# A change to a kernel

A Trainium2 kernel in Tile. Each change is traced through the code before it is run; then its result is given, and at the end why.

## The inputs

From the reference program:

~~~python
D_MODEL = 1024
BATCH = 1
SEQ = 256
DEPTH = 2
HEAD_DIM = 64
A_HEADS = 6
A_WIDTH = A_HEADS * HEAD_DIM
B_Q_HEADS = 6
B_KV_HEADS = 2
B_WIDTH = B_Q_HEADS * HEAD_DIM
B_KV_WIDTH = B_KV_HEADS * HEAD_DIM
C_HEADS = 4
C_WIDTH = C_HEADS * HEAD_DIM
D_MIX = A_WIDTH + B_WIDTH + C_WIDTH
IN_SPLITS = (3 * A_WIDTH, A_WIDTH, 2 * A_HEADS, 2 * A_HEADS,
             B_WIDTH, B_KV_WIDTH, B_KV_WIDTH,
             2 * C_WIDTH, C_WIDTH, C_WIDTH, C_WIDTH)
D_IN = sum(IN_SPLITS)
CONV_K = 5
GDN_CHUNK = 64
HGRN_CHUNK = 64
Q_BLOCK = 128
GRID_W = 64
ROPE_AXIS_DIM = HEAD_DIM // 2
ROPE_THETA = 10000.0
MEM_TOKENS = 256
X_HEADS = 4
X_HEAD_DIM = D_MODEL // X_HEADS
D_FF = 2816
N_EXPERTS = 8
TOP_K = 2
D_FF_EXPERT = 3584
MOE_BLOCK = 128
N_DENSE = (DEPTH + 1) // 2
N_MOE = DEPTH // 2
DN_ALPHA = (2 * DEPTH) ** 0.25
DN_BETA = (8 * DEPTH) ** -0.25
LN_EPS = 1e-5
RMS_EPS = 1e-6
kernel_name = 'hybrid_parallel_heads_deepnorm_encoder'
~~~

The reference program's inputs, by name, type and shape:

~~~text
x: float32 [1, 256, 1024]
mem: float32 [1, 256, 1024]
w_in: float32 [2, 1024, 3480]
conv_w: float32 [2, 5, 1152]
gdn_a_log: float32 [2, 2, 6]
gdn_dt_bias: float32 [2, 2, 6]
gdn_norm_w: float32 [2, 64]
q_norm_w: float32 [2, 64]
k_norm_w: float32 [2, 64]
hgrn_lb_logits: float32 [2, 256]
hgrn_norm_w: float32 [2, 64]
w_out: float32 [2, 1024, 1024]
ln1_g: float32 [2, 1024]
ln1_b: float32 [2, 1024]
xq: float32 [2, 1024, 1024]
xk: float32 [2, 1024, 1024]
xv: float32 [2, 1024, 1024]
xo: float32 [2, 1024, 1024]
ln2_g: float32 [2, 1024]
ln2_b: float32 [2, 1024]
ffn_wg: float32 [1, 1024, 2816]
ffn_wu: float32 [1, 1024, 2816]
ffn_wd: float32 [1, 2816, 1024]
moe_router: float32 [1, 1024, 8]
moe_wg: float32 [1, 8, 1024, 3584]
moe_wu: float32 [1, 8, 1024, 3584]
moe_wd: float32 [1, 8, 3584, 1024]
ln3_g: float32 [2, 1024]
ln3_b: float32 [2, 1024]
~~~

## The kernel

This version passes the check below. Parts that the changes do not touch are left out, as marked.

~~~python
import math
from collections import defaultdict
from contextlib import ExitStack, contextmanager
import numpy as np
import concourse.bass as bass
import concourse.tile as tile
from concourse import mybir
from concourse._compat import with_exitstack
F32 = mybir.dt.float32
F32R = mybir.dt.float32r
I32 = mybir.dt.int32
U32 = mybir.dt.uint32
AF = mybir.ActivationFunctionType
OP = mybir.AluOpType
AX = mybir.AxisListType
PSUM = bass.MemoryType.PSUM
P = 128
D = 1024
KT = D // P
S = 256
NH = S // P
L = 2
HD = 64
AH, AW = 6, 384
CH, CW = 4, 256
D_IN = 3480
D_FF = 2816
NE = 8
# ... lines 29 to 41 left out
NX = 1
HSB = 1
# ... lines 44 to 57 left out
HALF = P // 2
LEVELS = (16, 8, 4, 2, 1)
def _constants():
# ... lines 61 to 64 left out
    parts = {}
# ... lines 66 to 72 left out
    parts["iotas"] = np.tile(p[None, :], (P, 1))
    e = np.arange(NE)
    parts["lower"] = np.tile((e[None, :] < e[:, None])[None], (P, 1, 1))
# ... lines 76 to 107 left out
        parts[k] = parts.pop(k)
    cols, where = [], {}
    at = 0
# ... lines 111 to 116 left out
def _tiles():
# ... lines 118 to 121 left out
    def down(i, n):
        return [(i, k, 2, 0, D) for k in range(0, n // P, 2)]
# ... lines 124 to 142 left out
    for name, tiles in _tiles().items():
        at = 0
# ... lines 145 to 149 left out
def tile_encoder(ctx: ExitStack, tc: tile.TileContext, a: dict, out: bass.AP, cw: dict):
    nc = tc.nc
    V, A, G, T, SY = nc.vector, nc.scalar, nc.gpsimd, nc.tensor, nc.sync
# ... lines 153 to 155 left out
    psa = ctx.enter_context(tc.tile_pool(name="psa", bufs=3, space=PSUM))
    psf = ctx.enter_context(tc.tile_pool(name="psf", bufs=1, space=PSUM))
    psb = ctx.enter_context(tc.tile_pool(name="psb", bufs=4, space=PSUM))
# ... lines 159 to 161 left out
    turn = [0]
    pbank = lambda name: bank(psb, "pb", name)
    qbank = lambda name: bank(psa, "pa", name)
    fbank = lambda name: bank(psf, "pf", name)
    def abank(name):
        turn[0] = (turn[0] + 1) % 4
        return bank(psa, "pa", name) if turn[0] else bank(psf, "pf", name)
    ln_end, gate, pieces = [], [-GATED], [PM]
    raws, parts, halves, last_load = [], [], [], []
# ... lines 171 to 175 left out
    def weights(name, bufs=2, side="left", ring=parts):
        with tc.tile_pool(name="W" + name, bufs=bufs, side=side, reuse_waits="tile") as pool:
# ... lines 178 to 182 left out
    cmx = cst.enter_context(tc.tile_pool(name="cmx", bufs=1, reuse_waits="tile"))
# ... lines 184 to 189 left out
    ident = small("ident")
# ... lines 191 to 194 left out
    before = small("before")
# ... lines 196 to 213 left out
    rows = cmx.tile([P, L, 280], F32, name="rows")
# ... lines 215 to 254 left out
    def in_turn(i):
        e = i.ins.engine
        if e in pinned:
            tc.add_manual_dep(i.ins, pinned[e].ins.name, mybir.DependencyInfo(
                mybir.DependencyClass.NoSync, mybir.DependencyReason.DATA), reason="in_turn")
        pinned[e] = i
    def wload(name, i, k0, n0, c0, n1, late=(), whole=None):
        n = n0 * n1
        W = rotate(parts)
        raw = rotate(raws).tile([P, 2048], F32, name="wr")
        at = where[name, i, k0, n0, c0, n1]
# ... lines 266 to 272 left out
        with ExitStack() as es:
# ... lines 274 to 277 left out
            if whole and whole[0] is not None:
                es.enter_context(tc.If(whole[0]))
            for s in (slice(j, j + c) for j in range(0, n, c)):
                act_i = A.activation(h[:, s], raw[:, s], AF.Copy)
                if whole:
                    in_turn(act_i)
                s0, s1 = s.start, s.stop
                if s0 < g:
                    m = slice(s0, min(s1, g))
                    dve_i = V.tensor_sub(l[:, m], raw[:, m], R_(h[:, m]))
                    if whole:
                        in_turn(dve_i)
# ... lines 290 to 293 left out
        return (v(h), v(l), v(raw)) if whole is not None else (v(h), v(l))
    def wload_halves(name, i, k0, n0, c0, n1, cols):
        n = n0 * n1
        raw = rotate(raws).tile([P, 2048], F32, name="wr")
        at = where[name, i, k0, n0, c0, n1]
        SY.dma_start(raw[:, :n], a[name][at:at + P * n].rearrange("(p n) -> p n", p=P))
        raw = raw[:, :n].rearrange("p (a b) -> p a b", a=n0)
        for j in range(2):
            W = halves[0]
            src = raw[:, :, j * n1 // 2:(j + 1) * n1 // 2] if cols else raw[:, j * n0 // 2:(j + 1) * n0 // 2]
            m = n0 if cols else n0 // 2
            h, l = (W.tile([P, 1024], F32R, name=t)[:, :n // 2].rearrange("p (a b) -> p a b", a=m) for t in ("hh", "hl"))
            A.activation(h, src, AF.Copy)
# ... lines 307 to 309 left out
    def run(steps):
        for _ in steps:
            pass
    def together(*parts):
        done = [0.0] * len(parts)
        live = list(range(len(parts)))
        while live:
            i = min(live, key=lambda i: done[i])
            try:
                done[i] = next(parts[i])
            except StopIteration:
                live.remove(i)
    def later(gen, n):
        while True:
            with tc.high_priority(offset=-n):
                i = next(gen, None)
            if i is None:
# ... lines 327 to 332 left out
    def proj_feat_steps(name, i, c0, ncol, xh, xl, evac, bank_=None):
        for c in range(0, ncol, 256):
# ... lines 335 to 339 left out
            for f in range(w // P):
                if small:
                    wh, wl = next(small)
                ps = (bank_ or pbank)("ps_f")
# ... lines 344 to 350 left out
    def proj_tok_steps(name, i, c0, w, xh, xl, evac, banks=None):
        pss = [b("ps_t") for b in banks or (pbank, pbank)]
# ... lines 353 to 366 left out
    def evac_split(h, l, ps):
        return A.activation(h, ps, AF.Copy), V.tensor_sub(l, ps, R_(h))
    def rms_rstd(dst, ss, n, bias=None):
        A.activation(dst, ss, AF.Ln, bias=eps_b, scale=1.0 / n)
        A.activation(dst, dst, AF.Exp, scale=-0.5, bias=z_b if bias is None else bias)
    def slots(pool, tag, size, bufs):
        def g(name, dims, dt=F32):
# ... lines 374 to 379 left out
            return t.rearrange(f"p ({' '.join(names)}) -> p {' '.join(names)}",
                               **{k: v for k, v in zip(names[1:], dims[1:])})
        return g
    def log_sig(dst, src):
        A.activation(dst, src, AF.Exp, scale=-1.0)
        A.activation(dst, dst, AF.Ln, bias=1.0)
    def sigm(dst, src):
        log_sig(dst, src)
        A.activation(dst, dst, AF.Exp, scale=-1.0)
    def mixer(l, xh, xl, kctx):
        wi = ("w_in", l)
        with tc.tile_pool(name=f"mx{l}", bufs=1, reuse_waits="tile") as M, ExitStack() as mctx:
# ... lines 392 to 399 left out
            def ev_conv(f, ps):
# ... lines 401 to 405 left out
                A.activation(cpad[:, 2:S + 2], ps, AF.Copy)
                cv = cwt[:, l, f]
                V.tensor_scalar(qs(f), cpad[:, 0:S], cv[:, 0:1], None, op0=OP.mult)
                for t in range(1, 5):
                    V.scalar_tensor_tensor(qs(f), cpad[:, t:t + S], cv[:, t:t + 1], qs(f),
                                           op0=OP.mult, op1=OP.add)
# ... lines 412 to 428 left out
            def products(w, f0):
                pk = [bank(psa, "pa", w)[:, :AW].rearrange("p (t f i) -> p t f i", t=NH, f=3) for _ in range(2)]
                for hf in range(NH):
                    for h in range(AH):
                        e, f = h % 2, h // 2
                        r = slice(e * 64, e * 64 + 64)
                        for c in range(2):
                            o = slice(c * 64, c * 64 + 64)
                            ts = slice(hf * P + c * 64, hf * P + c * 64 + 64)
                            T.matmul(pk[e][o, hf, f, :], qkv[1][r, f, ts], qkv[f0 // 3][r, f, ts], start=True, stop=True)
                return pk
            def A1():
# ... lines 441 to 444 left out
                V.tensor_add(dt[:, 0], bd[:, :, 12:24], rows[:, l, None, 12:24].to_broadcast([P, NH, 12]))
                V.scalar_tensor_tensor(dt[:, 1], dt[:, 0], -1.0, dt[:, 0], op0=OP.mult, op1=OP.max)
                A.activation(dt[:, 1], dt[:, 1], AF.Exp, scale=-1.0)
                A.activation(dt[:, 2], dt[:, 1], AF.Ln, bias=1.0)
                V.scalar_tensor_tensor(dt[:, 0], dt[:, 0], 0.0, dt[:, 2], op0=OP.max, op1=OP.add)
# ... lines 450 to 466 left out
                pk = products("ps_kk", 3)
# ... lines 468 to 472 left out
                for n, ch in enumerate(chains):
# ... lines 474 to 483 left out
                    for q in range(4):
# ... lines 485 to 488 left out
                        else:
                            A.activation(o, i, AF.Copy)
                V.transpose(f2(rt), f2(rb))
                V.tensor_scalar(wm, rt, -1.0, None, op0=OP.mult)
# ... lines 493 to 500 left out
            def A1c(LT, wm):
# ... lines 502 to 509 left out
                for n, ch in enumerate(chains):
                    one, two = (U, Tt) if ch[1] == 0 else (Tt, U)
                    A.activation(one[ch], wb[:, :, n * 6:n * 6 + 6].rearrange("p j h -> p h j"), AF.Copy)
                    V.transpose(fl(two[ch]), fl(one[ch]))
                Ys = small_t("rb")
                for ch in chains:
# ... lines 516 to 518 left out
                    for q in range(4):
                        r = slice(q * 32, q * 32 + 32)
                        A.activation(u64[r, :, (q % 2) * 32:(q % 2) * 32 + 32], U[ch][r], AF.Copy)
# ... lines 522 to 524 left out
                    for c in range(2):
# ... lines 526 to 529 left out
                        A.activation(Y[t], ps1[t], AF.Copy)
                        for h in range(AH):
                            T.matmul(ps2[s, h, :], Y[t, h, :], U[ch][t, h, :], start=True, stop=True)
                        V.tensor_scalar(u64[s, :, cs], ps2[s], -1.0, None, op0=OP.mult)
                    U64[ch] = u64
                return U64
            def A1b(beta, ld, DB):
                unit(0, 2)
                unit(2, 1)
                pq = products("ps_kq", 0)
# ... lines 540 to 543 left out
                for w in range(2):
                    for hf in range(NH):
                        ps = bank(psa, "pa", "ps_kv")
                        for f in range(3):
                            T.transpose(ps[:, f * P:(f + 1) * P], qkv[1 + w][:, f, hf * P:(hf + 1) * P], ident)
                        A.activation(kv[w][hf], ps[:, :AW].rearrange("p (h d) -> p h d", h=AH), AF.Copy)
# ... lines 550 to 572 left out
            def A2(k_t, v_t, beta, ef, cdp, fb, AT, U64, col_b):
# ... lines 574 to 578 left out
                for hf in range(NH):
                    for d in range(2):
# ... lines 581 to 589 left out
                        A.activation(uv, ps, AF.Copy)
# ... lines 591 to 597 left out
                        for c in range(2):
# ... lines 599 to 606 left out
                            A.activation(wt[:, :, c, :], ps, AF.Copy)
# ... lines 608 to 638 left out
                for hf in range(NH):
# ... lines 640 to 673 left out
                    for f in range(3):
                        T.transpose(ps[:, f * P:(f + 1) * P], oa[:, 2 * f:2 * f + 2].rearrange("p h d -> p (h d)"), ident)
                    o = (slice(None), slice(0, 3), slice(hf * P, hf * P + P))
                    evac_split(mh[o], ml[o], ps[:, :AW].rearrange("p (f t) -> p f t", f=3))
            zs = [g_("zs", (AH, HD)) for _ in range(NH)]
            bd = M.tile([P, NH, 24], F32, name="bd")
            def ev_z(hf, ps):
# ... lines 681 to 683 left out
                G.tensor_mul(zs[hf], zs[hf], rows[:, l, None, 24:88].to_broadcast([P, AH, HD]))
# ... lines 685 to 698 left out
            A.activation(bdT[0:24], pb[0:24, :S], AF.Copy)
            pb = bank(psb, "pb", "ps_bt")[:, :NH * 24].rearrange("p (h c) -> p h c", h=NH)
            for hf in range(NH):
                T.transpose(pb[:, hf], bdT[0:24, hf * P:hf * P + P], ident[0:24, 0:24])
            A.activation(bd, pb, AF.Copy)
# ... lines 704 to 711 left out
            def ev_q(f, ps):
                sgm = g2("sgm", (S,))
                sigm(sgm, ps)
                V.scalar_tensor_tensor(qc[:, f], sgm, 0.125, ps, op0=OP.mult, op1=OP.mult)
# ... lines 716 to 718 left out
            def ev_c0(hf, ps):
                A.activation(vb[:, hf].rearrange("p h d -> p (h d)"), ps[:, 0:128], AF.Copy)
                log_sig(sg[hf][:, 0], ps[:, 128:384])
            def ev_c1(hf, ps):
                log_sig(sg[hf][:, 1], ps[:, 0:256])
                A.activation(ci[:, hf], ps[:, 256:512], AF.Copy)
# ... lines 725 to 731 left out
            halves.append(hst.enter_context(tc.tile_pool(name=f"wh{l}", bufs=2, side="right", reuse_waits="tile")))
# ... lines 733 to 735 left out
            def fill():
                yield from proj_tok_steps(*wi, 3 * AW, AW, xh, xl, ev_z, (qbank, fbank))
                yield from proj_tok_steps(
                    *wi, 1560, 512, xh, xl,
                    lambda hf, ps: A.activation(qk[hf], ps.rearrange("p (h d) -> p h d", h=8), AF.Copy), (qbank, fbank))
# ... lines 741 to 753 left out
            ME = (wst if l == L - 1 else kctx).enter_context(
                tc.tile_pool(name=f"me{l}", bufs=1, side="right", reuse_waits="tile"))
# ... lines 756 to 759 left out
            def more():
# ... lines 761 to 764 left out
            together(A2(*a2), mixer_b(l, M, g2, qk, vb, mh, ml), more())
            rest = lambda: run(memory_v(l, 1, *mem, vx, (qbank, qbank)))
        return mh, ml, kx, vx, rest, ME
    def memory(parts):
        mr = rotate(raws).tile([P, 2048], F32, name="wr").rearrange("p (k t) -> p k t", k=KT)
        SY.dma_start(mr, a["memT"].rearrange("(k p) t -> p k t", p=P))
        for k0 in (0, 4):
            evac_split(*(t[:, k0:k0 + 4] for t in (*parts, mr)))
        return parts
    def memory_k(l, memh, meml, kx):
        n = 0
        for _ in proj_feat_steps("xk", l, 0, D, memh, meml, lambda f, ps: A.activation(kx[:, f], ps, AF.Copy), fbank):
            n += 1
            yield n / 64
    def memory_v(l, c, memh, meml, vx, banks=None):
        n = 0
        for _ in proj_tok_steps("xv", l, c * 512, 512, memh, meml,
                                lambda hf, ps: A.activation(vx[:, hf, c * 512:c * 512 + 512], ps, AF.Copy), banks):
            n += 1
            yield n / 16
    def head_norm(M, o, nh, gate, tag):
# ... lines 786 to 788 left out
        V.tensor_reduce(ss[:, 0], sq, axis=AX.X, op=OP.add)
# ... lines 790 to 792 left out
    def softmax_rows(M, ps, n, scale, pt):
        st = M.tile([P, 3, n], F32, name="sm", bufs=3)
        V.tensor_reduce(st[:, 0], ps, axis=AX.X, op=OP.max)
        V.tensor_scalar(st[:, 0], st[:, 0], -scale, None, op0=OP.mult)
        for i in range(n):
            A.activation(pt[:, i], ps[:, i], AF.Exp, scale=scale, bias=st[:, 0, i:i + 1], accum_out=st[:, 1, i:i + 1])
        V.reciprocal(st[:, 2], st[:, 1])
        for i in range(n):
            V.tensor_scalar(pt[:, i], pt[:, i], st[:, 2, i:i + 1], None, op0=OP.mult)
    def mixer_b(l, M, g_, qk, vb, mh, ml):
        qkT = [M.tile([P, 2, S], F32, name="qkT", bufs=2) for _ in range(2)]
        for hf in range(NH):
# ... lines 805 to 808 left out
            V.tensor_reduce(ss[:, 0], rt, axis=AX.X, op=OP.add)
            rms_rstd(ss[:, 1], ss[:, 0], HD)
            V.tensor_mul(q, q, ss[:, 1, :, None].to_broadcast([P, 8, HD]))
            G.tensor_mul(q[:, 0:6], q[:, 0:6], rows[:, l, None, 88:152].to_broadcast([P, 6, HD]))
            G.tensor_mul(q[:, 6:8], q[:, 6:8], rows[:, l, None, 152:216].to_broadcast([P, 2, HD]))
# ... lines 814 to 826 left out
            for f in range(4):
                T.transpose(ps[:, f], rt[:, 2 * f:2 * f + 2].rearrange("p h d -> p (h d)"), ident)
            for i in range(2):
                A.activation(qkT[i][:, :, hf * P:hf * P + P], ps[:, 2 * i:2 * i + 2], AF.Copy)
        for t in range(3):
            for e in range(2):
# ... lines 833 to 839 left out
                pt = g_("pt", (2, S))
                softmax_rows(M, ps, 2, 0.125, pt)
                pp = bank(psb, "pb", "ps_PT").rearrange("p (k q) -> p k q", k=2)
                for hf in range(NH):
                    for k in range(2):
                        T.transpose(pp[:, k, hf * P:hf * P + P], pt[:, hf, k * P:k * P + P], ident)
                A.activation(PT, pp, AF.Copy)
# ... lines 847 to 851 left out
                evac_split(mh[oe, 3 + h // 2, :], ml[oe, 3 + h // 2, :], po[oe, :S])
                yield (e + 2 * t + 1) / 6
    def mixer_c(l, MS, big, c2, g2, M, sg, qc, ci, cg, oc):
# ... lines 855 to 857 left out
        for hf in range(NH):
            sl = g_("sl", (2, CW))
            A.activation(sl, sg[hf], AF.Exp, scale=-1.0)
            if l > 0:
                V.tensor_mul(sl, sl, lb[:, 1, None, :].to_broadcast([P, 2, CW]))
                V.tensor_add(sl, sl, lb[:, 0, None, :].to_broadcast([P, 2, CW]))
                A.activation(sg[hf], sl, AF.Ln)
            sign = 1.0 if l > 0 else -1.0
            kf.append(g_("kf", (2, CW)))
            V.tensor_scalar(kf[hf], sl, -1.0, 1.0, op0=OP.mult, op1=OP.add)
            lfh.append(M.tile([P, 2, CW], F32R, name="lfh", bufs=2))
            lfl.append(M.tile([P, 2, CW], F32R, name="lfl", bufs=2))
            A.activation(lfh[hf], sg[hf], AF.Copy, scale=sign)
            V.scalar_tensor_tensor(lfl[hf], sg[hf], sign, R_(lfh[hf]), op0=OP.mult, op1=OP.subtract)
        kT = [c2("kT", (2, S)) for _ in range(2)]
        for hf in range(NH):
            ps = bank(psb, "pb", "ps_kT").rearrange("p (d h t) -> p d h t", d=2, h=2)
            for d in range(2):
                for hp in range(2):
                    T.transpose(ps[:, d, hp], kf[hf][:, d, hp * P:hp * P + P], ident)
            for d in range(2):
                A.activation(kT[d][:, :, hf * P:hf * P + P], ps[:, d], AF.Copy)
# ... lines 880 to 883 left out
        for hf in range(NH):
# ... lines 885 to 891 left out
            qd.append(g_("qd", (2, 2, P)))
# ... lines 893 to 908 left out
        for step in range(7):
            for d in range(2):
# ... lines 911 to 922 left out
                else:
                    for hp in range(2):
                        V.scalar_tensor_tensor(sa[m // 4][:, m % 4, hp], sa[n // 4][:, n % 4, hp], cd[d][:, hp, n:n + 1], ps[:, hp],
                                               op0=OP.mult, op1=OP.add)
        pa = M.tile([P, NH, CH, 32], F32, name="pa")
        yield 0.5
        for hf in range(NH):
            tok = slice(hf * P, hf * P + P)
            pss = [bank(psb, "pb", "ps_P")[:, :AW].rearrange("p (l h i) -> p l h i", l=6, h=2) for _ in range(2)]
            for l0, l1 in ((0, 3), (3, 5)):
                X = []
                for d in range(2):
                    X.append(big("X", (3, 2, P)))
# ... lines 936 to 958 left out
            for e in range(2):
# ... lines 960 to 966 left out
                V.tensor_reduce(pa[:, hf, e::2], mk.rearrange("p l h i -> p h i l"), axis=AX.X, op=OP.add)
        for hf in range(NH):
# ... lines 969 to 974 left out
            A.activation(o, po, AF.Copy)
# ... lines 976 to 987 left out
            G.tensor_mul(gt, gt, rows[:, l, None, 216:280].to_broadcast([P, CH, HD]))
            head_norm(MS, o, CH, gt, "c")
    def mixed_c(oc, mh, ml):
        for hf in range(NH):
            ps = bank(psb, "pb", "ps_mC")
            for f in range(2):
                T.transpose(ps[:, f * P:(f + 1) * P], oc[hf][:, 2 * f:2 * f + 2].rearrange("p h d -> p (h d)"), ident)
            o = (slice(None), slice(6, 8), slice(hf * P, hf * P + P))
            evac_split(mh[o], ml[o], ps[:, :CW].rearrange("p (f t) -> p f t", f=2))
# ... lines 997 to 1000 left out
    def affine(e, x, mean, rstd, lp, to=None):
        if e is V:
            to = x if to is None else to
            V.scalar_tensor_tensor(to, x, mean, lp[:, 0], op0=OP.subtract, op1=OP.mult)
            V.scalar_tensor_tensor(to, to, rstd, lp[:, 1], op0=OP.mult, op1=OP.add)
        else:
            G.tensor_scalar(x, x, mean, rstd, op0=OP.subtract, op1=OP.mult)
            G.tensor_mul(x, x, lp[:, 0])
            G.tensor_add(x, x, lp[:, 1])
    def resid_ln(l, i, pool, srcs, rows_ready=None, parts=None):
# ... lines 1011 to 1013 left out
        def add(hf, c, ps):
            xs = x[:, hf, c * 512:c * 512 + 512]
            V.scalar_tensor_tensor(xs, xs, ALPHA, ps, op0=OP.mult, op1=OP.add)
        th, tl = parts() if parts else opT("xT")
        def norm(hf):
# ... lines 1019 to 1023 left out
            for c in range(2):
# ... lines 1025 to 1027 left out
                for k in range(4):
                    T.transpose(ps[:, k, :], x[:, hf, (4 * c + k) * P:(4 * c + k + 1) * P], ident)
                o = (slice(None), slice(4 * c, 4 * c + 4), slice(hf * P, (hf + 1) * P))
                ln_end[:] = evac_split(th[o], tl[o], ps)
        srcs(add, norm)
        gate[0] = FREE0 if i == 0 else FREE
        if rows_ready is not None:
# ... lines 1035 to 1038 left out
    def tok_out(w, xh, xl):
        def srcs(add, norm):
            ws = [[wload(*w, kh * 4, 4, c * 512, 512) for kh in range(2)] for c in range(2)]
            pss = [[bank(psb, "pb", "ps_t") for _ in range(2)] for _ in range(NH)]
            for hf, ks in ((0, range(0, 6)), (1, range(0, HOLD)), (0, range(6, KT)), (1, range(HOLD, KT))):
                ts = slice(hf * P, (hf + 1) * P)
                for c in range(2):
                    ps = pss[hf][c]
                    for k in ks:
                        wh, wl = ws[c][k // 4]
# ... lines 1049 to 1053 left out
                    if ks[-1] == KT - 1:
                        add(hf, c, ps)
# ... lines 1056 to 1058 left out
    def cross(l, mh, ml, kx, vx, rest, ME):
        with (tc.tile_pool(name=f"cx{l}", bufs=1, reuse_waits="tile") as C,
              tc.tile_pool(name=f"lp{l}", bufs=1, reuse_waits="tile") as LP):
            qx = C.tile([P, KT, S], F32, name="qx", tag="qx")
            xh, xl = resid_ln(l, 0, LP, tok_out(("w_out", l), mh, ml), parts=lambda: pair(ME, "xT"))
            rest()
            oh, ol = opT("ox")
            def probs(h):
# ... lines 1067 to 1071 left out
                pt = C.tile([P, NH, S], F32, name="pt", tag="pt", bufs=2)
                softmax_rows(C, ps, NH, 1.0 / 16, pt)
                return pt
            def values(h, pt):
                pp = abank("ps_xp").rearrange("p (k q) -> p k q", k=2)
                for hf in range(NH):
                    for k in range(2):
                        T.transpose(pp[:, k, hf * P:hf * P + P], pt[:, hf, k * P:k * P + P], ident)
                PT = C.tile([P, 2, S], F32, name="PT", bufs=2)
                A.activation(PT, pp, AF.Copy)
# ... lines 1082 to 1086 left out
                evac_split(oh[:, 2 * h:2 * h + 2], ol[:, 2 * h:2 * h + 2], po)
            pt = None
            for h in range(XH):
                proj_feat("xq", l, h * 256, 256, xh, xl,
                          lambda f, ps: A.activation(qx[:, 2 * h + f], ps, AF.Copy))
                if h:
                    values(h - 1, pt)
                pt = probs(h)
            values(XH - 1, pt)
# ... lines 1096 to 1098 left out
            def ready(hf):
                A.activation(tok[0][:, hf], x[:, hf], AF.Copy)
                G.tensor_sub(tok[1][:, hf], x[:, hf], R_(tok[0][:, hf]))
            return resid_ln(l, 1, LP, tok_out(("xo", l), oh, ol), rows_ready=ready), tok
    def ffn(l, i, xh, xl):
        with tc.tile_pool(name=f"ff{l}", bufs=1, reuse_waits="tile") as FP:
            nch = D_FF // 256
            def srcs(add, norm):
                ys = [[bank(psb, "pb", "ps_y") for _ in range(2)] for _ in range(NH)]
                def down(c, hh, hl):
                    dh, dl = wload("ffn_wd", i, 2 * c, 2, 0, D)
                    for hf in range(NH):
                        ts = slice(hf * P, hf * P + P)
                        for k in range(2):
                            b, e = c == 0 and k == 0, c == nch - 1 and k == 1
                            for n in range(2):
                                ns = slice(n * 512, n * 512 + 512)
                                T.matmul(ys[hf][n], hh[:, k, ts], dh[:, k, ns], start=b, stop=False)
                                T.matmul(ys[hf][n], hh[:, k, ts], dl[:, k, ns], start=False, stop=False)
                                T.matmul(ys[hf][n], hl[:, k, ts], dh[:, k, ns], start=False, stop=e)
                        if c == nch - 1:
                            for n in range(2):
                                add(hf, n, ys[hf][n])
                    if c == nch - 1:
                        for hf in range(NH):
                            norm(hf)
                prev = None
                for c in range(nch):
                    hh = FP.tile([P, 2, S], F32R, name="hh", bufs=3)
                    hl = FP.tile([P, 2, S], F32R, name="hl", bufs=3)
                    gs = FP.tile([P, 2, S], F32, name="gs", bufs=2)
                    gu = [wload(w, i, 0, KT, c * 256, 256) for w in ("ffn_wg", "ffn_wu")]
                    for f in range(2):
# ... lines 1132 to 1139 left out
                        sigm(gs[:, f], ps[:, 0])
                        V.tensor_mul(gs[:, f], gs[:, f], ps[:, 0])
                        V.tensor_mul(gs[:, f], gs[:, f], ps[:, 1])
                    A.activation(hh, gs, AF.Copy)
                    V.tensor_sub(hl, gs, R_(hh))
                    if prev:
                        down(*prev)
                    prev = (c, hh, hl)
                down(*prev)
            return resid_ln(l, 2, FP, srcs)
    def moe(l, i, xh, xl, xth, xtl):
        with weights("r3", NX, ring=raws), tc.tile_pool(name="mo", bufs=1, reuse_waits="tile") as O:
            pl = bank(psb, "pb", "ps_rt")[:, :4 * NE].rearrange("p (h w e) -> p h w e", h=NH, w=2)
            ps = bank(psb, "pb", "ps_r")
            for hf in range(NH):
                ts = slice(hf * P, hf * P + P)
                for k in range(KT):
                    T.matmul(pl[:, hf], xh[:, k, ts], rts[:, k], start=k == 0, stop=False, skip_group_check=True)
                    T.matmul(pl[:, hf, 0], xl[:, k, ts], rts[:, k, 0], start=False, stop=k == KT - 1, skip_group_check=True)
            sm = lambda nm: O.tile([P, NH, NE], F32, name=nm)
            bc = lambda ap: ap[:, :, None].to_broadcast([P, NH, NE])
            lg, rank, oh1, oh2, gate, sel = (sm(n) for n in ("lg", "rank", "oh1", "oh2", "gate", "sel"))
            m = O.tile([P, 6, NH], F32, name="m12")
            V.tensor_reduce(lg, pl.rearrange("p h w e -> p h e w"), axis=AX.X, op=OP.add)
            own = lg[:, :, :, None].to_broadcast([P, NH, NE, NE])
            other = lg[:, :, None, :].to_broadcast([P, NH, NE, NE])
            ge = O.tile([P, 2, 2 * P], F32, name="ge", tag="hs", bufs=HSB)
# ... lines 1167 to 1171 left out
            V.tensor_reduce(rank, eq, axis=AX.X, op=OP.add)
            V.tensor_scalar(sel, rank, 1.5, None, op0=OP.is_lt)
            for j, oh in ((0, oh1), (1, oh2)):
                V.tensor_scalar(oh, rank, float(j), None, op0=OP.is_equal)
                V.tensor_mul(gate, lg, oh)
                V.tensor_reduce(m[:, j], gate, axis=AX.X, op=OP.add)
            V.tensor_sub(m[:, 2], m[:, 1], m[:, 0])
            A.activation(m[:, 3], m[:, 2], AF.Exp)
            V.tensor_scalar(m[:, 4], m[:, 3], 1.0, None, op0=OP.add)
            V.reciprocal(m[:, 4], m[:, 4])
            V.tensor_mul(m[:, 5], m[:, 3], m[:, 4])
            V.tensor_mul(oh1, oh1, bc(m[:, 4]))
            V.tensor_mul(oh2, oh2, bc(m[:, 5]))
            V.tensor_add(gate, oh1, oh2)
            pp = ps[:, 16:16 + 4 * NE].rearrange("p (w h e) -> p w h e", w=2, h=NH)
            T.matmul(pp[:, 0], before, sel, start=True, stop=True)
            T.matmul(pp[:, 1], ones, sel, start=True, stop=True)
            slot = sm("slot")
            V.tensor_scalar(slot, sel, -1000.0, 1000.0, op0=OP.mult, op1=OP.add)
            V.tensor_add(slot, slot, pp[:, 0])
            V.tensor_add(slot[:, 1], slot[:, 1], pp[:, 1, 0])
            cnt = O.tile([P, NE + 1], F32, name="cnt")
            cnti = O.tile([P, NE + 1], I32, name="cnti")
            few = O.tile([P, 2, NE], F32, name="few")
            upper = O.tile([P, P], F32, name="upper")
            def counting():
                V.tensor_copy(cnt[:, 0:NE], pp[:, 1, 0])
                V.tensor_add(cnt[:, 0:NE], cnt[:, 0:NE], pp[:, 1, 1])
                V.tensor_reduce(cnt[:, NE:NE + 1], cnt[:, 0:NE], axis=AX.X, op=OP.max)
                in_turn(V.tensor_copy(cnti, cnt))
# ... lines 1202 to 1208 stand in the diff
                packs = sl is slot
                keep = lambda *ins: [in_turn(i) for i in ins if packs]
                pd = O.tile([P, NH, P], F32R, name="pd", tag="pd", bufs=2)
                for hf in range(NH):
                    i = V.tensor_scalar(pd[:, hf], iotas, sl[:, hf, e:e + 1], None, op0=OP.is_equal)
                    keep(i)
                if not pd_end:
                    counting()
                pd_end.append(i)
                many = None
                if packs:
                    load = lambda *on: nc.values_load(cnti[0:1, e:e + 1], engines=[i.engine for i in on], min_val=0, max_val=S)
                    c = load(T)
                    many = c > HALF, load(A, V) > HALF, c <= HALF
                g = act.tile([P, 2, KT, P], F32R, name="xg", tag="opTl" if lane else "opTh")
                gw = O.tile([P, KT, P], F32, name=f"gw{lane}") if packs else None
                at = [None, None]
                def rows_of(n):
                    ns = slice(n * 512, n * 512 + 512)
                    pg = qbank("ps_gr")
# ... lines 1229 to 1235 stand in the diff
                    pg = spare("ps_gt").rearrange("p (k t) -> p k t", k=4)
                    for k in range(4):
                        keep(T.transpose(pg[:, k], at[n][:, k * P:(k + 1) * P], ident))
                    at[n] = pg
                def take(n):
                    ks = slice(4 * n, 4 * n + 4)
                    keep(*evac_split(g[:, 0, ks], g[:, 1, ks], at[n]))
                def take_whole(n):
                    if packs:
                        keep(A.activation(gw[:, 4 * n:4 * n + 4], at[n], AF.Copy))
                return (g[:, 0], g[:, 1], gw), many, (rows_of, turn_rows, take, take_whole)
            def expert_run(lanes, sl, late=False, summed=None):
# ... lines 1248 to 1254 stand in the diff
                            if j == 0:
                                turn(many, i)
                            T.matmul(out, h[:, k], wl, start=False, stop=False)
                            T.matmul(out, l[:, k], wh, start=False, stop=z)
                    def paired():
                        for j in range(0, len(ws), 2):
                            for f in range(2):
# ... lines 1262 to 1269 stand in the diff
                    with tc.If(many[0]) as c:
# ... lines 1271 to 1300 stand in the diff
                            dh, dl, w = ws[f // 2]
# ... lines 1302 to 1308 stand in the diff
                    cols = iotas
                    if many is not None:
                        cols = O.tile([P, P], F32, name="cols")
                        keep(V.scalar_tensor_tensor(cols, upper, few[:, 0, e:e + 1], iotas, op0=OP.mult, op1=OP.add))
                    for hf in range(NH):
                        keep(V.tensor_scalar(pg[:, hf], cols, sl[:, hf, e:e + 1], None, op0=OP.is_equal))
                    yield
                    pT = fbank("ps_pT")
                    for hf in range(NH):
                        keep(T.matmul(pT[:, S:S + 1], pg[:, hf], gate[:, hf, e:e + 1], start=hf == 0, stop=hf == NH - 1))
                    for hf in range(NH):
                        keep(T.transpose(pT[:, hf * P:hf * P + P], pg[:, hf], ident))
                    yield
                    gs = O.tile([P, 1], F32, name="gs", bufs=2)
                    pgT = O.tile([P, S], F32R, name="pgT", tag="pd", bufs=2)
                    keep(A.activation(gs, pT[:, S:S + 1], AF.Copy))
                    keep(A.activation(pgT, pT[:, :S], AF.Copy))
                    yield
                    final = e == steps[-1][0]
                    def take(n):
                        yh = O.tile([P, 512], F32R, name="yh", tag="hh", bufs=2)
                        yl = O.tile([P, 512], F32R, name="yl", tag="hl", bufs=2)
                        keep(A.activation(yh, ye[n], AF.Copy, scale=gs))
                        keep(V.scalar_tensor_tensor(yl, ye[n], gs, R_(yh), op0=OP.mult, op1=OP.subtract))
                        return yh, yl
                    def give(n, yh, yl):
                        pos = [bank(psb, "pb", "ps_co") for _ in range(NH)]
                        for part, last in ((yh, False), (yl, True)):
                            for hf in range(NH):
                                keep(T.matmul(pos[hf], pgT[:, hf * P:hf * P + P], part, start=not last, stop=last))
                        for hf in range(NH):
                            xs = x[:, hf, n * 512:n * 512 + 512]
                            if first:
                                keep(V.scalar_tensor_tensor(xs, xs, ALPHA, pos[hf], op0=OP.mult, op1=OP.add))
                            else:
                                keep(V.tensor_add(xs, xs, pos[hf]))
                            if final and summed:
                                summed(hf, n)
                    if final:
                        for n in range(2):
                            y = take(n)
                            yield
                            give(n, *y)
                        yield
                        return
                    ys = [take(n) for n in range(2)]
                    yield
                    for n in range(2):
                        give(n, *ys[n])
# ... lines 1358 to 1365 stand in the diff
                    for p, q in zip(lanes[1], lanes[0][LEAD:]):
                        steps += [p, q]
                    steps += lanes[1][len(lanes[0]) - LEAD:]
                order, made = [], {}
                for n, step in enumerate(steps):
                    order += [(*step, "g", 0), (*step, "g", 1), (*step, "u", 0), (*step, "u", 1)]
                    if n:
                        order += [(*steps[n - 1], "d", 0), (*steps[n - 1], "d", 1)]
                order += [(*steps[-1], "d", 0), (*steps[-1], "d", 1)]
                def split(n=1):
                    for _ in range(n):
                        if not order:
                            return
                        e, c, w, j = key = order.pop(0)
                        cond = () if counts[e] is None else counts[e][1:2]
                        held = ()
                        if late and (e, c) == steps[0]:
                            cond, held = (None,), ln_end[:1]
                        if w == "d":
# ... lines 1385 to 1393 stand in the diff
                        ye[:] = [pbank("ps_ye") for _ in range(2)]
# ... lines 1395 to 1401 stand in the diff
                when = lambda n, point, f, *args: todo[n, point].append(lambda: f(*args))
                def at(n, point):
                    for f in todo.pop((n, point), ()):
                        f()
                def begin(e, lane, spare):
                    gs, many, job = gather(e, sl, lane, spare)
                    counts[e] = many
                    states[e] = gs, many, job, []
                def end(e):
                    _, many, _, ye = states[e]
                    states[e] = combine(e, many, ye, late and e == steps[0][0])
                    go(states[e])
                job = lambda e, i, n: states[e][2][i](n)
                more = lambda e: go(states[e])
                begin(steps[0][0], 0 if late else 1, pbank)
                for lane, of in enumerate(lanes):
                    for e in dict(of):
                        n = steps.index((e, 0))
                        if n:
                            when(n - 1, "G", begin, e, lane, fbank)
                            when(n - 1, "T", job, e, 0, 0)
                            when(n - 1, "U", job, e, 1, 0)
                            when(n - 1, "U", job, e, 0, 1)
                            when(n - 1, "F", job, e, 2, 0)
                            when(n - 1, "F", job, e, 3, 0)
                            when(n - 1, "D", job, e, 1, 1)
                            when(n - 1, "S", job, e, 2, 1)
                            when(n - 1, "S", job, e, 3, 1)
                for e in {e: 0 for e, c in steps}:
# ... lines 1431 to 1437 stand in the diff
                        when(n + 2, "U", more, e)
                split(2)
                e = steps[0][0]
                for f, n in zip((0, 0, 1, 2, 1, 2, 3, 3), (0, 1, 0, 0, 1, 1, 0, 1)):
                    job(e, f, n)
                split(2)
# ... lines 1444 to 1481 stand in the diff
            shift = O.tile([P, 1], F32, name="shift")
            def stats(hf, n):
                return V.bn_stats(st[:, hf, n], x[:, hf, n * 512:n * 512 + 512])
            def finish():
                normed = rotate(raws).tile([P, 2048], F32, name="wr").rearrange("p (h d) -> p h d", h=NH)
                for hf in range(NH):
                    V.bn_aggr(mv[:, hf, 0:2], st[:, hf])
                A.activation(mv[:, :, 2], mv[:, :, 1], AF.Sqrt, bias=lne_b)
                V.reciprocal(mv[:, :, 3], mv[:, :, 2])
                V.scalar_tensor_tensor(shift, mv[:, 0, 0:1], -1.0, mv[:, 0, 3:4], op0=OP.mult, op1=OP.mult)
                for hf in range(NH):
                    for n in range(2):
                        ns = slice(n * 512, n * 512 + 512)
                        xs, to = x[:, hf, ns], normed[:, hf, ns]
                        if hf == 0 and n == 1:
                            A.activation(to, xs, AF.Identity, bias=shift, scale=mv[:, hf, 3:4])
                            G.tensor_mul(to, to, lp[:, 0, ns])
                            G.tensor_add(to, to, lp[:, 1, ns])
                        else:
                            affine(V, xs, mv[:, hf, 0:1], mv[:, hf, 3:4], lp[:, :, ns], to)
                        SY.dma_start(out[hf * P:(hf + 1) * P, n * 512:n * 512 + 512], to)
            expert_run((range(NE // 2), range(NE // 2, NE)), slot, late=True, summed=lambda hf, n: in_turn(stats(hf, n)))
# ... lines 1504 to 1508 left out
            with tc.If(big > P):
                for e in range(NE):
                    ce = nc.values_load(cnti[0:1, e:e + 1], min_val=0, max_val=S)
                    with tc.If(ce > P):
                        expert_run([[e]], slot2)
# ... lines 1514 to 1518 left out
    with tc.tile_pool(name="xin", bufs=1) as xin:
        xt = xin.tile([P, KT, S], F32, name="xt")
        for k0 in (0, 4):
            ks = slice(k0, k0 + 4)
            SY.dma_start(xt[:, ks], a["xT"].rearrange("(k p) t -> p k t", p=P)[:, ks])
            evac_split(xh[:, ks], xl[:, ks], xt[:, ks])
    KX = ctx.enter_context(tc.tile_pool(name="kx", bufs=1, side="right", reuse_waits="tile"))
    raws.append(KX)
    wst = ctx.enter_context(ExitStack())
    wst.enter_context(weights("a", side="right"))
    for l in range(L):
# ... lines 1530 to 1535 left out
        last = l == L - 1
        if last:
            cst.close()
        more = ctx.enter_context(ExitStack())
        more.enter_context(weights(f"r{l}", NRAW - 2 if last else RB, ring=raws))
        more.enter_context(weights(f"c{l}", WL if last else WB))
        x2 = cross(l, mh, ml, kx, vx, rest, ME)
        kctx.close()
        raws.append(KX)
# ... lines 1545 to 1550 left out
        if not last:
            more.close()
def layout(inputs):
    f = {k: np.asarray(v) for k, v in inputs.items()}
    c, where = _constants()
    rows = np.concatenate([f["gdn_a_log"].reshape(L, 12), f["gdn_dt_bias"].reshape(L, 12), f["gdn_norm_w"],
                           f["q_norm_w"], f["k_norm_w"], f["hgrn_norm_w"]], 1)
    arrays = {
        "consts": c, "rows": rows, "lbl": f["hgrn_lb_logits"],
# ... lines 1560 to 1564 left out
    for k, tiles in _tiles().items():
# ... lines 1566 to 1582 left out
~~~

## The check

Each version is built for the chip and then run in the instruction-level simulator with its race detector on. The run must end, and the outputs must be finite and agree with the reference within bounds. A version can fail by a data race, a semaphore race, a deadlock, NaN or inf, wrong values, a read of memory that it has not written, or a refusal by the build. The simulator fills memory that was never written with NaN and refuses most reads of bytes that still belong to an earlier tile. Tile gives a tile its slot at its first write; tiles of one tag take their slots in the order in which the code first writes them, while other ready work may be reordered; a deadlock over slots is found when the kernel is built. The race detector takes semaphore waits and drains, with what follows from them, as order. Queue order serves between TensorE's matmuls and transposes, except in the row-tile case below; on another engine it does not order a compute instruction's write after an earlier compute instruction's read, whatever the distance. It also counts as data races, when nothing orders them, two engines on one PSUM bank and 32-partition quadrant, reads included; two matmuls from different row tiles of one tiling mode into one bank and quadrant; and two Pool instructions in which different Q7 cores both read or both write the same 16 partitions, the cores being counted from each operand's start partition. A wait on an engine's compute instruction covers its earlier compute instructions. Most reads of SBUF or PSUM bytes last written under another tensor's name are refused, padding included.

## Change 1, to the kernel above

~~~diff
--- before.py
+++ after.py
@@ -1202,7 +1202,7 @@
                 V.tensor_scalar(few[:, 0], cnt[:, 0:NE], HALF + 0.5, None, op0=OP.is_lt)
                 V.tensor_scalar(few[:, 1], few[:, 0], -1.0, 1.0, op0=OP.mult, op1=OP.add)
                 V.tensor_scalar(upper, iotas, HALF - 0.5, -float(HALF), op0=OP.is_gt, op1=OP.mult)
-            slot2 = sm("slot2")
+            slot2 = sel
             V.tensor_scalar(slot2, slot, -float(P), None, op0=OP.add)
             pd_end = []
             def gather(e, sl, lane, spare):
@@ -1229,7 +1229,7 @@
                     for i, src in enumerate((xth, xtl)):
                         for hf in range(NH):
                             keep(T.matmul(pg, pd[:, hf], src[:, hf, ns], start=i + hf == 0, stop=i + hf == NH))
-                    rows = O.tile([P, 512], F32, name="rows", tag="fe", bufs=2)
+                    rows = O.tile([P, 512], F32, name="rows", tag="fe" if spare is pbank else "hs", bufs=2 if spare is pbank else HSB)
                     keep(A.activation(rows, pg, AF.Copy))
                     at[n] = rows
                 def turn_rows(n):
@@ -1248,7 +1248,7 @@
                 NC = FE // 512
                 pend = []
                 turn = lambda many, *ins: [in_turn(i) for i in ins if many is not None]
-                def products(many, ws, h, l, hw, fold=None):
+                def products(many, ws, h, l, hw):
                     def passes():
                         for j, (out, k, wh, wl, _, b, z) in enumerate(ws):
                             i = T.matmul(out, h[:, k], wh, start=b, stop=False)
@@ -1262,8 +1262,6 @@
                                 out, k, _, _, w, _, _ = ws[j + f]
                                 T.matmul(out[f * HALF:f * HALF + HALF], hw[:, k, :HALF], w, start=ws[j][5], stop=ws[j + 1][6],
                                          skip_group_check=True)
-                        if fold:
-                            fold()
                     if many is None:
                         passes()
                         return
@@ -1271,30 +1269,31 @@
                         passes()
                     with c.Else():
                         paired()
-                def folds(e, pt):
+                def taken(pt):
                     fe = O.tile([P, 512], F32, name="fe", tag="fe", bufs=2)
-                    in_turn(A.activation(fe, pt, AF.Copy))
-                    return lambda: T.matmul(pt[:HALF], fold[e], fe, start=False, stop=True, skip_group_check=True)
-                def gates(gs, pt, ws, many, fo):
+                    in_turn(A.activation(fe, pt, AF.Copy)) if sl is slot else A.activation(fe, pt, AF.Copy)
+                    return fe
+                def gates(gs, pt, ws, many):
                     todo = []
                     for kh in range(2):
                         wh, wl, w = ws[kh]
                         for k4 in range(4):
                             k = kh * 4 + k4
                             todo.append((pt, k, wh[:, k4], wl[:, k4], w[:, k4], k == 0, k == KT - 1))
-                    products(many, todo, *gs, fo)
-                def turned(many, hs):
-                    pT = fbank("ps_hT").rearrange("p (f t) -> p f t", f=4)
-                    turn(many, *[T.transpose(pT[:, f], hs[:, f * P:f * P + P], ident) for f in range(4)])
-                    hw = None
-                    if many is not None:
-                        hw = O.tile([P, 4, P], F32, name="hw", bufs=1)
-                        turn(many, A.activation(hw, pT, AF.Copy))
+                    products(many, todo, *gs)
+                def turned(many, e, fes):
+                    pTs = [new("ps_hT").rearrange("p (f t) -> p f t", f=4) for new in (fbank, qbank)]
+                    for pT, fe in zip(pTs, fes):
+                        turn(many, *[T.matmul(pT[:, f], fe[:, f * P:f * P + P], fold[e], start=True, stop=True) for f in range(4)])
+                    hs = O.tile([P, 4, P], F32, name="hs", tag="hs", bufs=HSB)
+                    turn(many, A.activation(hs, pTs[0], AF.Silu))
+                    hw = O.tile([P, 4, P], F32, name="hw", bufs=1)
+                    turn(many, V.tensor_mul(hw, hs, pTs[1]))
                     hh = O.tile([P, 4, P], F32R, name="hh", tag="hh", bufs=2)
                     hl = O.tile([P, 4, P], F32R, name="hl", tag="hl", bufs=2)
-                    turn(many, *evac_split(hh, hl, pT))
+                    turn(many, *evac_split(hh, hl, hw))
                     return hh, hl, hw
-                def down(many, c, cols, rows, hs, ye, ws, fo):
+                def down(many, c, cols, rows, hs, ye, ws):
                     todo = []
                     for n in cols:
                         for f in rows:
@@ -1302,7 +1301,7 @@
                             b, z = c == 0 and f == 0, c == NC - 1 and f == 3
                             ns = slice(n * 512, n * 512 + 512)
                             todo.append((ye[n], f, dh[:, f % 2, ns], dl[:, f % 2, ns], w[:, f % 2, ns], b, z))
-                    products(many, todo, *hs, fo)
+                    products(many, todo, *hs)
                 def combine(e, many, ye, first):
                     keep = lambda *ins: turn(many, *ins)
                     pg = O.tile([P, NH, P], F32, name="pg", tag="pd", bufs=2)
@@ -1358,8 +1357,13 @@
                         yield
                 fold, counts = {}, {}
                 def folding(e):
-                    fold[e] = O.tile([P, HALF], F32, name="fold", bufs=2)
-                    V.tensor_scalar(fold[e], ident[:, HALF:], few[:, 0, e:e + 1], None, op0=OP.mult)
+                    if sl is not slot:
+                        fold[e] = ident
+                        return
+                    fold[e] = O.tile([P, P], F32, name="fold", bufs=2)
+                    lo, hi = slice(0, HALF), slice(HALF, P)
+                    V.scalar_tensor_tensor(fold[e][:, lo], ident[:, hi], few[:, 0, e:e + 1], ident[:, lo], op0=OP.mult, op1=OP.add)
+                    V.tensor_scalar(fold[e][:, hi], ident[:, hi], few[:, 1, e:e + 1], None, op0=OP.mult)
                 lanes = [[(e, c) for e in lane for c in range(NC)] for lane in lanes]
                 steps = lanes[0][:LEAD] if len(lanes) > 1 else lanes[0]
                 if len(lanes) > 1:
@@ -1385,9 +1389,9 @@
                             made[key] = wload("moe_wd", i * NE + e, 4 * c + 2 * j, 2, 0, D, (), cond)
                         else:
                             made[key] = wload("moe_w" + w, i * NE + e, j * 4, 4, c * 512, 512, held, cond)
-                def down_steps(many, e, c, hs, ye, by_cols=False):
+                def down_steps(many, e, c, fes, ye, by_cols=False):
                     split()
-                    parts = turned(many, hs)
+                    parts = turned(many, e, fes)
                     split()
                     yield
                     if c == 0:
@@ -1395,7 +1399,7 @@
                     ws = [made.pop((e, c, "d", j)) for j in range(2)]
                     for j in range(2):
                         cols, rows = ((j,), range(4)) if by_cols else (range(2), (2 * j, 2 * j + 1))
-                        down(many, c, cols, rows, parts, ye, ws, None)
+                        down(many, c, cols, rows, parts, ye, ws)
                         yield
                 go = lambda gen: next(gen) if gen else None
                 todo, states = defaultdict(list), {}
@@ -1431,7 +1435,7 @@
                     n = steps.index((e, NC - 1))
                     when(n, "T", end, e)
                     when(n, "U", more, e)
-                    when(n, "S", more, e)
+                    when(n, "F", more, e)
                     if n + 1 < len(steps):
                         when(n + 1, "M", more, e)
                         when(n + 2, "G", more, e)
@@ -1444,38 +1448,35 @@
                 prev = None
                 for n, (e, c) in enumerate(steps):
                     gs, many, _, ye = states[e]
-                    if c == 0 and many is not None:
+                    if c == 0:
                         folding(e)
                     ptg, ptu = qbank("ps_gu"), qbank("ps_gu")
                     ws = [[made.pop((e, c, w, j)) for j in range(2)] for w in "gu"]
                     last = down_steps(*prev) if prev else None
-                    gates(gs, ptg, ws[0], many, None)
+                    gates(gs, ptg, ws[0], many)
                     at(n, "G")
                     go(last)
                     at(n, "T")
-                    fg = folds(e, ptg) if many is not None else None
-                    gates(gs, ptu, ws[1], many, fg)
+                    fes = [taken(ptg)]
+                    gates(gs, ptu, ws[1], many)
                     at(n, "U")
                     split()
-                    fu = folds(e, ptu) if many is not None else None
+                    fes.append(taken(ptu))
                     at(n, "F")
                     go(last)
-                    if fu:
-                        with tc.If(many[2]):
-                            in_turn(fu())
+                    prev = many, e, c, fes, ye
+                    if n == len(steps) - 1:
+                        final = down_steps(*prev, by_cols=True)
+                        go(final)
                     at(n, "D")
                     go(last)
-                    hs = O.tile([P, 512], F32, name="hs", tag="hs", bufs=HSB)
-                    turn(many, A.activation(hs, ptg, AF.Silu))
                     split()
                     at(n, "S")
                     split()
-                    turn(many, V.tensor_mul(hs, hs, ptu))
                     at(n, "M")
                     split()
-                    prev = many, e, c, hs, ye
-                last, comb = down_steps(*prev, by_cols=True), states[prev[1]]
-                for gen in last, last, comb, last, comb, comb:
+                last, comb = final, states[prev[1]]
+                for gen in last, comb, last, comb, comb:
                     go(gen)
             st = act.tile([P, NH, 2, 6], F32, name="bst", bufs=2)
             mv = act.tile([P, NH, 4], F32, name="mv", bufs=2)
~~~

### Trace

1. Hunks in order.
 - `slot2 = sel`: drops one small tile; the write goes into `sel`.
 - `rows` takes tag "fe" (2 slots) with `pbank`, else tag "hs" (HSB = 1 slot).
 - `products`, `gates` and `down` lose the fold callback.
 - `folds` becomes `taken`, a copy PSUM to `fe`.
 - `turned` takes two `fe` tiles, multiplies by `fold[e]` into one pf and one pa bank, then writes `hs`, `hw` (1 slot), `hh`, `hl`.
 - `fold[e]` grows to [P,P], or is `ident` for the second run.
 - `down_steps` signature changes.
 - The second `more` moves from "S" to "F".
 - The main loop drops the Silu and product in token layout. It starts `final` inside the last step, between "F" and "D".

2. `slot2 = sel`. Earlier uses of `sel` are the two matmuls with `before` and `ones`, and `V.tensor_scalar(slot, sel, ...)`. The overwrite reads `slot`, which got `pp[:, 0]` and `pp[:, 1, 0]`, so both matmuls come earlier by data. Tile also tracks the write after read. No later printed line reads `sel` as a selection; lines 1504 to 1508 are left out. `sl is slot` still tells the runs apart, since `sel` is another tile.

3. `rows` under "hs" with one slot. For an expert starting at step n, the order in step n-1 is: "G" begins it; `go(last)` runs `turned`, writing `hs` and reading it in `V.tensor_mul(hw, hs, pTs[1])`; "T" writes rows(0); "U" runs `job 1,0`, which transposes rows(0), and then `job 0,1`, which writes rows(1); "D" transposes rows(1). Each new holder of the slot is written after the last traced reader of the old one. The opening runs both `rows_of` calls before any transpose, but there `spare is pbank` gives two "fe" slots. The job that starts at step 0 meets no `last`. `ge` has 512 floats as well and is finished by then. Closed.

4. "fe", 2 slots. The opening rows are read by `job 1,0` and `job 1,1` before the first `taken`. Step n takes ptg after "T" and ptu after "U"; the previous pair is read in `turned`, by the `go(last)` after "G". Step N-1: its pair is read by `go(final)`. Two slots hold.

5. PSUM pa, 3 slots. First writes in a step are: ptg, `ps_hT` (second), ps_gr(0), ptu, ps_gr(1). The ptg and ptu of the step before are already released by `taken`. Ptg takes one, hT the second, gr(0) the third; ptu takes hT's or gr(0)'s, since the V product and the `rows` copy precede it; gr(1) likewise. No holder waits on a later reader.

6. PSUM pf, 1 slot. A normal step: hT (read by Silu), ps_gt(0) at "U" read at "F", ps_gt(1) at "D" read at "S". An ending expert writes `ps_pT` at "U". In the last step `go(final)` wants pf before "D". Is `ps_pT` free? The third resume does `A.activation(gs, ...)` and `A.activation(pgT, ...)`, now at "F", which precedes `go(final)`. The old "S" would have been late; the new line closes it. LEAD is left out; a step that both ends one expert and prepares another needs particular values (such as 7 or 1). In that case the "U" write of pT already preceded the "F" reads of ps_gt before this change.

7. Generator counts. `combine` yields after pg, pT and gs/pgT, taking T, U, F. The tail is `last, comb, last, comb, comb`: down columns 0; take 0; down columns 1; give 0 and take 1; give 1. `down_steps` has its first yield in `go(final)` and two left. All output rows receive both `give` calls.

8. Weights. Four loads precede the loop, step 0 makes 4 splits, and later steps 6. In step N-1: two splits in `last` make d(N-2), the one after "U" makes d(N-1,0), and the first in `final` makes d(N-1,1). The pops find their keys. Live weight tiles then are d(N-2,1), d(N-1,0) and d(N-1,1), below the four (g,g,u,u) live at a step's start.

9. `hw`, 1 slot. In a normal step hw is written after "G" and read at "F" and "D", and the next write is a step later. In step N-1 it differs: `go(final)` traces `V.tensor_mul(hw, ...)` while hw(N-2) still has the `paired` readers of the second `down`, traced after "D". Does this close a cycle? The new V write waits for those T matmuls. They need hh, hl and hw of N-2, d(N-2,1) and ye, all made earlier. Their T order places them after the final hT matmuls, which need `fes`, `fold[e]`, pf and pa, all free. No T instruction before them needs the new `hw`, `hh` or `hl`; no A or V instruction after the product in `in_turn` order feeds them. So V and A wait and T passes. This stands on the If unit of T being schedulable while the V product waits; Tile schedules the block as a discrete unit and lets other ready work move. The second run has `passes` only, without reading `hw`.

10. `hh`/`hl`, 2 slots. In the last step (N-2) and (N-1) are live together, which fits. `take(0)` then finds the N-2 slot free, and `give(0)` frees one before `take(1)` writes.

11. Values. `T.matmul(pT[:, f], fe[chunk], fold[e])` gives fe chunk transposed times fold. Column j < 64 gets row j plus few times row 64+j; column 64+j gets (1-few) times row 64+j. With few = 1, the halves of `paired` (even k below, odd k above) add, and the upper columns are 0; `Silu(0)` times 0 is 0. With few = 0 it is a plain transpose. Silu comes after the fold for the gate, and the product after both folds. `hw[:, k, :HALF]` then holds the right tokens. Both halves of pt are written in either branch, so `taken` reads no unwritten bytes. Few's threshold 64.5 agrees with `c > HALF`.

12. Legality. `V.tensor_mul(hw, hs, pTs[1])` has one PSUM input, as the Trainium skill's PSUM page requires (at most one tensor input for VectorE). Fold and fe are both F32, the output is 512 floats in one bank, and each matmul starts and stops alone on its own columns; start clears bits, not data. `fold` reads `ident` and `few`, written by `counting` in the first gather. A reads the pf bank and V the pa bank, so no shared bank; the `ident` slices start at partition 0.

13. `fold`, 2 slots. An expert's last reader is `turned` one step after its end; the next in that lane starts two steps after it. Two lanes give two live tiles.

14. Space. Fold adds 512 bytes per partition and `slot2` gives back at least 64; the total cannot be formed from the printed lines.

15. Weighing. No certain fault was found. The riskiest new access is the last step's write of `hw` over hw(N-2); it closes because `down(...)` on T depends on nothing after `V.tensor_mul(hw, hs, pTs[1])`. If that reading of the If unit were wrong, a build deadlock would come first, and a refusal for space is the smaller remaining risk. The forecast is a pass.

Verdict before the run: it passes the check (chance of passing: 73 in 100).

### Result

The version passed the check. It also gave the right result on a Trainium2 chip.

## Why change 1 passed

A near version deadlocked:

~~~text
DeadlockException: Deadlock detected!
Tile ps_hT_20460 (needed by I-20462, InstMatmult from kernel.py::1287) is waiting for a slot of tag 'pf' of pool 'psf' (bufs=1); all of that tag's slots are held by ps_pT_20418.
If the tiles on a line above must be live at the same time, raise bufs= for their tag or give some of them another tag.
  line 1580, in kernel: with tile.TileContext(nc, schedule_with_timeline_sim=True) as tc:
~~~

From that version to this one:

~~~diff
--- before.py
+++ after.py
@@ -1436,5 +1436,5 @@
                     when(n, "T", end, e)
                     when(n, "U", more, e)
-                    when(n, "S", more, e)
+                    when(n, "F", more, e)
                     if n + 1 < len(steps):
                         when(n + 1, "M", more, e)
~~~

The tightest place is the single slot of `pf` in the last step. The new `final = down_steps(*prev, by_cols=True)` with `go(final)` stands between "F" and "D". It makes `turned` write `ps_hT` through `fbank`. The ending expert's `combine` has written `ps_pT` to the same slot at "U".

The readers that free it are `A.activation(gs, pT[:, S:S + 1], AF.Copy)` and the `pgT` copy, in the third resume of `combine`. `when(n, "F", more, e)` traces that resume in `at(n, "F")`, before `go(final)`.

The near version had "S" there. For `many` not None, `keep` and `turn` pin both sides by `in_turn`, so the two copies come behind the Silu on A. The Silu needs `ps_hT`, `ps_hT` needs the slot, and the slot needs the copies. The message names exactly this pair: `ps_hT_20460` waits for `pf`, held by `ps_pT_20418`. That the last step is meant is likely, since the message gives no step. For experts that end earlier, the next `ps_hT` comes a step later, after "S", so the late resume did no harm there.

The deciding rule is the one slot (`bufs=1`) of `psf`, from the code and the message, together with the pinned order in the code.

The trace in hindsight. Step 6 decided it: it found the `ps_pT` hold on `pf`, placed the third resume at "F" before `go(final)`, and said that "The old "S" would have been late". The near version's message confirms this. Recounted: 6 splits in later steps (2 in `down_steps`, 4 in the loop; the last step calls 2 more through `go(final)`), 3 yields of `combine` by "F", 512 bytes added by `fold`, 64 returned by `slot2`.

Step 9 rested on how Tile schedules an If unit while the `hw` product waits; the pass settles that doubt for this build. Step 6 left `LEAD` open because its line is not printed, and step 14 could form no total; the build that went through settles both for these values. The chip's right result is a run of its own.

To carry over. When a step that writes a one-slot PSUM tag is moved earlier in a pinned schedule, check that the last reader of the slot's present holder is traced before it, above all in the last trip, where the tail was rearranged.
